# A change to a kernel

A Trainium2 kernel in raw Bass. Each change is traced through the code before it is run; then its result is given, and at the end why.

## The inputs

From the reference program:

~~~python
D_MODEL = 1024
BATCH = 1
SEQ = 512
DEPTH = 2
N_MIXERS = 2
EPS = 1e-6
NEG_INF = -1e30
FORCE_SCORE = 1e9
N_HEADS = 16
HEAD_DIM = 64
N_KV_GROUPS = 4
HEADS_PER_GROUP = N_HEADS // N_KV_GROUPS
ATTN_WIDTH = N_HEADS * HEAD_DIM
KV_WIDTH = N_KV_GROUPS * HEAD_DIM
CMP_BLOCK = 32
CMP_STRIDE = 16
CMP_HIDDEN = 256
SEL_BLOCK = 64
SEL_TOPK = 16
WINDOW = 512
Q_BLOCK = 64
NSA_IN = ATTN_WIDTH + 6 * KV_WIDTH + 3 * N_HEADS + ATTN_WIDTH
SSM_WIDTH = D_MODEL
SSM_GROUP = 16
SSM_GROUPS = SSM_WIDTH // SSM_GROUP
SSM_STATE = 64
SCAN_CHUNK = 128
DT_MIN = 1e-3
DT_MAX = 1e-1
DEPTH_2 = 1
RET_HEADS = 4
RET_DK = 128
RET_DV = 256
RET_CHUNK = 128
GLA_HEADS = 4
GLA_DK = 128
GLA_DV = 256
GLA_RANK = 16
GLA_TAU = 16.0
GLA_LOG_GATE_MIN = -1.0
GLA_CHUNK = 64
SWA_Q_HEADS = 16
SWA_KV_HEADS = 4
SWA_HEAD_DIM = 64
SWA_WINDOW = 128
N_BRANCH = 3
BRANCH_WIDTH = RET_HEADS * RET_DV
D_FF = -(-8 * D_MODEL // (3 * 256)) * 256
NORM_EPS = 1e-6
GN_EPS = 1e-5
D_IN = sum(IN_SPLITS)
def setup_inputs(seed=0):
    out = dict(first_inputs(seed))
    for name, value in second_inputs(seed + 1).items():
        if name != "x":
            out[name + "_2"] = value
    return out
def setup_inputs(seed=0):
    import zlib
    import numpy as np
    out = dict(_drawn_inputs(seed))
    spreads = {}
    factors = {'l0_norm': 4.169,
     'l0_cmp_k_pe': 8.0,
     'l0_cmp_v_pe': 8.0,
     'l1_norm': 5.293,
     'l1_lambda_re': 8.0,
     'l1_b_re': 2.787,
     'l1_b_im': 2.768,
     'l1_c_re': 2.811,
     'l1_c_im': 2.799,
     'ret_norm_b_2': 5.272,
     'attn_sinks_2': 5.125}
    for name, (base, spread) in spreads.items():
        noise = np.random.default_rng([zlib.crc32(name.encode()), seed]).standard_normal(out[name].shape)
        drawn = base * np.exp(spread * noise) if base else spread * noise
        out[name] = __import__('jax').numpy.asarray(drawn.astype(out[name].dtype))
    for name, factor in factors.items():
        out[name] = (out[name] * factor).astype(out[name].dtype)
    return out
~~~

## The kernel

This version passes the check below. Parts that the changes do not touch are left out, as marked.

~~~python
from collections import deque
from contextlib import ExitStack
import numpy as np
import concourse.bass as bass
from concourse import mybir
F32 = mybir.dt.float32
F32R = mybir.dt.float32r
U32 = mybir.dt.uint32
ALU = mybir.AluOpType
ACT = mybir.ActivationFunctionType
AX = mybir.AxisListType.X
S = 512
# ... lines 13 to 23 left out
class Events:
# ... lines 25 to 35 left out
    def up(self, sem, *names):
        return self._step(sem, 1, names)
# ... lines 38 to 42 left out
    def now(self, sem):
        n = self.count.get(sem, 0)
        return (self.handle(sem), n) if n else (None, 0)
    def at(self, *name):
        if self.known is None:
            return None, 0
        sem, n = self.known[name]
        return (self.handle(sem), n) if n else (None, 0)
class Passed:
    def __init__(self, engine):
        self.engine = engine
        self.done = {}
    def wait_ge(self, handle, n):
        if handle is not None and self.done.get(handle, 0) < n:
            self.done[handle] = n
            self.engine.wait_ge(handle, n)
# ... lines 59 to 62 left out
        self.of = {}
        self.before = {}
# ... lines 65 to 67 left out
        self.of[key] = i
# ... lines 69 to 73 left out
class Plan:
# ... lines 75 to 77 left out
        self.tiles = {}
        self.bank = Rota(8)
# ... lines 80 to 98 left out
    def piece(self, name, at, lo, n, split=True):
# ... lines 100 to 103 left out
        self.tiles[key] = (src, K, M)
# ... lines 105 to 123 left out
        at = [self.piece(w, (col,), 0, 1024) for w, col in keys]
# ... lines 125 to 147 left out
        self.tiles[key] = (src, K, 128)
# ... lines 149 to 669 left out
        keys, at = self.leading([("w_fg", 0), ("w_fu", 0)], "h3")
# ... lines 671 to 773 left out
    def gla(self):
# ... lines 775 to 787 left out
        for h in range(4):
# ... lines 789 to 801 left out
            for n in range(7):
                self.bank.take(("gv", h, n))
                self.step("gla_st", h, n)
                self.bank.give(("gv", h, n))
# ... lines 806 to 808 left out
            for i in range(2):
                self.bank.take(("go", h, i))
            self.step("gla_o", h)
            for i in range(2):
                self.bank.give(("go", h, i))
            self.tick(2)
            for e in range(2):
                self.bank.take(("gt", h, e))
            self.step("gla_t", h)
            self.tick()
            for e in range(2):
# ... lines 820 to 822 left out
                self.bank.give(("gt", h, e))
# ... lines 824 to 912 left out
def tensor(c, pe):
    on = Passed(pe)
    up, at, now, bank, before = c.ev.up, c.ev.at, c.ev.now, c.banked, c.before
    plan = c.plan
    PE = "pe_banked"
    def mm(key, i, base, k0, k1, ends):
# ... lines 919 to 924 left out
        for k in range(k0, k1):
            cols = slice((k - base) * M, (k - base + 1) * M)
# ... lines 927 to 935 left out
    def pair(keys, pieces):
        src = plan.tiles[keys[0]][0]
        hi, lo = c.moving[src]
        for k in range(KT):
            cols = slice(k * 128, k * 128 + 128)
# ... lines 941 to 952 left out
    def mm_half(key, i, k0, k1, a):
        src, K, M = plan.tiles[key]
        cut = slice(a * 256, a * 256 + 256)
# ... lines 956 to 961 left out
        for k in range(k0, k1):
            cols = slice((k - k0) * 128, (k - k0) * 128 + 128)
# ... lines 964 to 981 left out
    def lead(keys, pieces, k, a):
        hi, lo = c.moving[plan.tiles[keys[0]][0]]
        cols, cut = slice(k * 128, k * 128 + 128), slice(a * 256, a * 256 + 256)
# ... lines 985 to 1003 left out
    def tok(keys, i, j, n, kper, src):
# ... lines 1005 to 1007 left out
        for t, key in enumerate(keys):
# ... lines 1009 to 1011 left out
            rows = slice(t * 128, t * 128 + 128)
            for kk in range(kper):
                k = j * kper + kk
                cols = slice(kk * n, kk * n + n)
# ... lines 1016 to 1024 left out
    def tok_twin(keys, i, j, src):
# ... lines 1026 to 1028 left out
        for t in range(4):
# ... lines 1030 to 1032 left out
            rows = slice(t * 128, t * 128 + 128)
            for kk in range(4):
                k = j * 4 + kk
                cols = slice(kk * 256, kk * 256 + 256)
# ... lines 1037 to 1063 left out
    def vecs():
        on.wait_ge(*at("ident"))
    def gate_t():
# ... lines 1067 to 1069 left out
        for t in range(4):
            m = pe.transpose(b[:, t * 48:t * 48 + 48], c.gT[:, t * 128:t * 128 + 128], c.ident[0:48, 0:48])
# ... lines 1072 to 1109 left out
    def soft_in(r):
# ... lines 1111 to 1114 left out
        for j in range(4):
            x = pe.transpose(b[:, j * 128:j * 128 + 128], c.pcT[:, r, j * 128:j * 128 + 128], c.ident[:, :])
        x.then_inc(*up(PE, ("cq", r)))
    def cmp_t(r):
# ... lines 1119 to 1121 left out
        for j in range(4):
            x = pe.transpose(b[:, j * 128:j * 128 + 128], c.sC[:, j * 128:j * 128 + 128], c.ident[:, :])
# ... lines 1124 to 1143 left out
    def nc(u):
        t, a, j = plan.units[u]
        for i, part in enumerate(plan.nsa_parts(j)):
            b = bank(("p", u, i))
            on.wait_ge(*before(plan.bank, ("p", u, i)))
            for m, (br, k) in enumerate(part):
                on.wait_ge(*at("pn", u, br))
                x = pe.transpose(b[:, m * 128:m * 128 + 128], c.P(u)[:, br, k * 128:k * 128 + 128], c.ident[:, :])
            x.then_inc(*up(PE, ("p", u, i)))
    def nd(u):
        t, _, j = plan.units[u]
        g2, r = t // 4, t % 4
        q = slice(j * 128, j * 128 + 128)
# ... lines 1157 to 1186 left out
    def prep_wt(b, i, hf):
# ... lines 1188 to 1190 left out
        for q in range(4):
            x = pe.transpose(k[:, q * 128:q * 128 + 128],
                             c.WT[i][:, 4 * hf + q, :, :].rearrange("p k n -> p (k n)"), c.ident[:, :])
        x.then_inc(*up(PE, ("wt", b, i, hf)))
    def rsS():
# ... lines 1196 to 1198 left out
        for t in range(4):
            for a in range(2):
                x = pe.matmul(b[a * 64:a * 64 + 64, t:t + 1], c.rs[:, :].rearrange("p (n s) -> p s n", s=8)[:, 2 * t + a, :],
                              c.ident[:, 0:1], start=True, stop=True)
        x.then_inc(*up(PE, ("rsS",)))
    def rows(b):
        for i in range(2):
# ... lines 1206 to 1208 left out
            for g in range(8):
                x = pe.transpose(u[:, g * 64:g * 64 + 64], c.Z[:, 8 * i + g, :, :].rearrange("p s n -> p (s n)"),
                                 c.ident[0:64, 0:64])
# ... lines 1212 to 1225 left out
    def outputs(b):
        CA, T = c.mCA[b % 2], c.mT[b % 2]
        halves = [slice(0, 64), slice(64, 128)]
# ... lines 1229 to 1232 left out
        for q in range(4):
            cols = slice(q * 128, q * 128 + 128)
            for i in range(2):
                for side in range(2):
                    p, h = q + 4 * i, side ^ i
                    pe.matmul(ys[i][halves[side], cols], c.U[b][:, 2 * p + h, :], T[:, 2 * p + h, :],
                              start=(q == 0), stop=False, skip_group_check=True)
        on.wait_ge(*at("xs", b))
        for q in range(4):
            cols = slice(q * 128, q * 128 + 128)
            for part in range(2):
                for i in range(2):
                    for side in range(2):
                        p, h = q + 4 * i, side ^ i
                        x = pe.matmul(ys[i][halves[side], cols], c.Xs[b % 2][halves[h], part, p, :],
                                      CA[halves[h], part, p, 1:9, :].rearrange("p k n -> p (k n)"),
                                      start=False, stop=(part == 1), skip_group_check=True)
                    if (q, part) == (3, 1):
                        x.then_inc(*up(PE, ("y", b, i)))
    def turned(b):
        for i in range(2):
            y = bank(("yt", b, i))
            on.wait_ge(*before(plan.bank, ("yt", b, i)))
            on.wait_ge(*at("Yo", b, i))
            for k in range(8):
                x = pe.transpose(y[:, k * 64:k * 64 + 64], c.Yo[:, i, k, :, :, :].rearrange("p q h n -> p (q h n)"),
                                 c.ident[0:64, 0:64])
            x.then_inc(*up(PE, ("yt", b, i)))
    def rsT():
        b = bank("rsT")
        on.wait_ge(*before(plan.bank, "rsT"))
        on.wait_ge(*at("rst"))
        for t in range(4):
            x = pe.matmul(b[:, t:t + 1], c.rst[:, t * 128:t * 128 + 128], c.ident[:, 0:1], start=True, stop=True)
        x.then_inc(*up(PE, ("rsT",)))
    def ret_s(u):
        h, kt = u // 4, u % 4
        W = S - 128 * kt
        b = bank(("rs", u))
        on.wait_ge(*before(plan.bank, ("rs", u)))
        on.wait_ge(*at("rq", h))
        on.wait_ge(*at("rk", h))
        pe.matmul(b[:, 0:W], c.rk[:, h, kt * 128:kt * 128 + 128], c.rq[:, h, kt * 128:S], start=True, stop=True).then_inc(
            *up(PE, ("rs", u)))
    def ret_p(u):
        h, kt = u // 4, u % 4
        W = S - 128 * kt
        on.wait_ge(*at("sT", u))
        on.wait_ge(*at("w_rv"))
        for e in range(2):
            if kt == 0:
                on.wait_ge(*before(plan.bank, ("ro", h, e)))
            col = h * 256 + e * 128
            x = pe.matmul(bank(("ro", h, e))[:, kt * 128:S], c.rv[:, kt, col:col + 128], c.sT[u % 3][:, 0:W],
                          start=(kt == 0), stop=(kt == 3))
        x.then_inc(*up(PE, ("rp", u)))
    def head_inv(gen, eps, dst):
        b = bank(("hi", gen))
        on.wait_ge(*before(plan.bank, ("hi", gen)))
        on.wait_ge(*at("hq", gen))
        pe.matmul(b, c.ones[:, :], c.sqb[plan.sqb.of["hq", gen, 0]], start=True, stop=True).then_inc(
            *up(PE, ("hi", gen), ("freed", ("hq", gen, 0))))
    def gla_z(h):
        b = bank(("gz", h))
        on.wait_ge(*before(plan.bank, ("gz", h)))
        on.wait_ge(*at("al"))
        on.wait_ge(*at("ga"))
        pe.matmul(b, c.al[:, h * 128:h * 128 + 128], c.ga[:, :], start=True, stop=True).then_inc(*up(PE, ("gz", h)))
    def gla_kd(h):
        b = bank(("gk", h))
        on.wait_ge(*before(plan.bank, ("gk", h)))
        on.wait_ge(*at("gta", h))
        for t in range(4):
            x = pe.transpose(b[:, t * 128:t * 128 + 128], c.ta[:, t * 128:t * 128 + 128], c.ident[:, :])
        x.then_inc(*up(PE, ("gk", h)))
    def gla_s(h):
        b = bank(("gs", h))
        q, k = c.gq[h % 2], c.gk[h % 2]
        on.wait_ge(*before(plan.bank, ("gs", h)))
        on.wait_ge(*at("gkinv", h))
        for n in range(8):
            p, t = 64 * (n % 2), n // 2
            x = pe.matmul(b[p:p + 64, t * 64:t * 64 + 64], k[:, n * 64:n * 64 + 64], q[:, n * 64:n * 64 + 64],
                          start=True, stop=True)
        x.then_inc(*up(PE, ("gs", h)))
    def gla_st(h, n):
        b = bank(("gv", h, n))
        p, t = 64 * (n % 2), n // 2
        on.wait_ge(*before(plan.bank, ("gv", h, n)))
        on.wait_ge(*at("kd", h))
        on.wait_ge(*at("w_gv"))
        pe.matmul(b[:, 0:256], c.kd[p:p + 64, t, :], c.gv[p:p + 64, t, h * 256:h * 256 + 256], start=True,
                  stop=True).then_inc(*up(PE, ("gv", h, n)))
    def gla_o(h):
        q = c.gq[h % 2]
        halves = [slice(0, 64), slice(64, 128)]
        for i in range(2):
# ... lines 1330 to 1353 stand in the diff
        halves = [slice(0, 64), slice(64, 128)]
        on.wait_ge(*at("sq", t))
        on.wait_ge(*at("sk", t // 4))
        for jj in range(2):
            b = [bank(("ws", u + a, jj)) for a in range(2)]
            for a in range(2):
                on.wait_ge(*before(plan.bank, ("ws", u + a, jj)))
            for j in (2 * jj, 2 * jj + 1):
                k0, W = c.span[j]
                col = (j % 2) * 256
                x = [pe.matmul(b[a][:, col:col + W], c.wq[halves[a], t, j * 128:j * 128 + 128],
                               c.wk[halves[a], t // 4, k0:k0 + W], start=True, stop=True) for a in range(2)]
            x[1].then_inc(*up(PE, ("ws", u, jj), ("ws", u + 1, jj)))
    def wc(u):
        on.wait_ge(*at("wn", u))
        for i in range(2):
            b = bank(("wp", u, i))
            on.wait_ge(*before(plan.bank, ("wp", u, i)))
            for n, (j, k) in enumerate(c.blocks[4 * i:4 * i + 4]):
                x = pe.transpose(b[:, n * 128:n * 128 + 128], c.Ps[u % 3][:, j, k * 128:k * 128 + 128], c.ident[:, :])
            x.then_inc(*up(PE, ("wp", u, i)))
    def wd(u):
        t = u // 2
        o = bank(("wo", t))
        on.wait_ge(*before(plan.bank, ("wo", t)))
        for i in range(2):
            on.wait_ge(*at("pTs", u, i))
            on.wait_ge(*at("pTs", u + 1, i))
        on.wait_ge(*at("w_sv"))
        for n, (j, k) in enumerate(c.blocks):
            nb, kt = c.span[j][1] // 128, c.span[j][0] // 128 + k
            for a in range(2):
                g = 2 * (t // 4) + a
                x = pe.matmul(o[a * 64:a * 64 + 64, j * 128:j * 128 + 128], c.wv[:, kt, g * 64:g * 64 + 64],
                              c.pTs[(u + a) % 4][:, n, :], start=(k == 0), stop=(k == nb - 1), skip_group_check=True)
        x.then_inc(*up(PE, ("wd", u), ("wd", u + 1)))
    walk(plan, dict(warm=warm, mm=mm, pair=pair, mm_half=mm_half, total_half=total_half, lead=lead, sum_h3=sum_h3, tok=tok, tok_twin=tok_twin, rsS=rsS, rows=rows, total=total, hold=hold, fence=fence, cmp_end=cmp_end,
                    vecs=vecs, gate_t=gate_t, cmp_w1=cmp_w1, cmp_out=cmp_out,
                    cmp_scores=cmp_scores, soft_in=soft_in, cmp_t=cmp_t, na=na, nc=nc, nd=nd, prep_k=prep_k, prep_wt=prep_wt,
                    states=states, outputs=outputs, turned=turned, rsT=rsT, ret_s=ret_s, ret_p=ret_p,
                    head_inv=head_inv, gla_z=gla_z, gla_kd=gla_kd, gla_s=gla_s, gla_st=gla_st, gla_o=gla_o, gla_t=gla_t,
                    ws=ws, wc=wc, wd=wd))
def walk(plan, steps):
    for name, *rest in plan.order:
        if name in steps:
            steps[name](*rest)
def scalar(c, act):
    on = Passed(act)
    up, at, now, bank, before = c.ev.up, c.ev.at, c.ev.now, c.banked, c.before
    plan = c.plan
    DID = "act_did"
    held = [None]
    def copy(o, i, **k):
        return act.activation(o, i, ACT.Copy, **k)
    def table(name):
        if held[0] != name:
            act.preload_act_table_set(name)
            held[0] = name
    def split(i):
        n = plan.pieces[i][3]
        q = plan.ring[i]
        on.wait_ge(*at("raw", i))
        if i in plan.ringbefore:
            on.wait_ge(*at("used", plan.ringbefore[i]))
        if i in plan.own:
            free_after("fence", 5)
        copy(c.whi[q][:, 0:n], c.raw[i % RR][:, 0:n]).then_inc(*up(DID, ("whi", i)))
    def free_after(name, *rest):
        on.wait_ge(*at(name, *rest, "pe_banked"))
        on.wait_ge(*at(name, *rest, "dve_did"))
        on.wait_ge(*at(name, *rest, "pool_did"))
    def fence(n):
        c.ev.stand(("fence", n), DID)
    def cmp_end():
        c.ev.stand(("cmp_end",), DID)
    def square(gen, k, acc, first):
        g = c.square_scale[gen](k)
        on.wait_ge(*at(*c.square_of[gen](k)))
        if first:
            if gen in c.acc_before:
                on.wait_ge(*at("total", c.acc_before[gen]))
# ... lines 1435 to 1447 left out
    def inv_half(gen, a):
# ... lines 1449 to 1454 left out
        on.wait_ge(*now(DID))
        table("exp_and_others")
        act.activation(dst, dst, ACT.Exp, scale=-0.5).then_inc(*up(DID, ("inv", gen, a)))
    def ev_half(gen, key, a):
        k = key[1]
        cut = slice(a * 256, a * 256 + 256)
# ... lines 1461 to 1473 left out
    def inv(gen, eps, scale, dst):
# ... lines 1475 to 1480 left out
        on.wait_ge(*now(DID))
# ... lines 1482 to 1504 left out
    def cmp_hid(i):
# ... lines 1506 to 1509 left out
        on.wait_ge(*now(DID))
# ... lines 1511 to 1524 left out
    def ev_q(key):
        b, t = bank(key), key[1]
        on.wait_ge(*at("tile", key))
        for a in range(2):
            half = slice(a * 64, a * 64 + 64)
            x = copy(c.qs[half, t, a, :], b[half, :], scale=-0.125)
        x.then_inc(*up(DID, ("qhi", t)))
    def ev_ksw(key):
# ... lines 1533 to 1535 left out
        for a in range(2):
            half, other = slice(a * 64, a * 64 + 64), slice(64 - a * 64, 128 - a * 64)
# ... lines 1538 to 1545 left out
    def cmp_scores(t):
        r, g2 = t % 4, t // 4
        for a in range(2):
            rows = slice(32 * (2 * g2 + a), 32 * (2 * g2 + a) + 32)
# ... lines 1550 to 1569 left out
    def prep_b(b):
# ... lines 1571 to 1574 left out
        for i in range(2):
            for h in range(2):
                half = slice(h * 64, h * 64 + 64)
# ... lines 1578 to 1647 left out
    def ev_su(key):
# ... lines 1649 to 1653 left out
        for t in (2 * i, 2 * i + 1):
            for a in range(2):
                half = slice(a * 64, a * 64 + 64)
# ... lines 1657 to 1665 left out
    def outputs(b):
        for i in range(2):
# ... lines 1668 to 1670 left out
            for side in range(2):
                half, h = slice(side * 64, side * 64 + 64), side ^ i
# ... lines 1673 to 1701 left out
    def rst():
# ... lines 1703 to 1706 left out
        on.wait_ge(*now(DID))
# ... lines 1708 to 1718 left out
    def ev_rows(key):
        name, m, t = key
        dst = c.gv
# ... lines 1722 to 1746 left out
    def head_inv(gen, eps, dst):
# ... lines 1748 to 1755 left out
        on.wait_ge(*now(DID))
# ... lines 1757 to 1764 left out
    def gla_z(h):
# ... lines 1766 to 1770 left out
        on.wait_ge(*now(DID))
        act.activation(c.tb[:, :], c.tb[:, :], ACT.Exp, scale=-1.0).then_inc(*up(DID))
        on.wait_ge(*now(DID))
        table("natural_log")
        act.activation(c.tb[:, :], c.tb[:, :], ACT.Ln, bias=c.ones[:, 0:1]).then_inc(*up(DID, ("tb0", h)))
    def gla_free(h):
        on.wait_ge(*at("gk", h))
        on.wait_ge(*at("St", h, 6))
# ... lines 1779 to 1787 left out
    def gla_kd(h):
        on.wait_ge(*at("gk", h))
        if h:
            on.wait_ge(*at("gv", h - 1, 6))
        copy(c.kd[:, :, :].rearrange("p t d -> p (t d)"), bank(("gk", h))).then_inc(
            *up(DID, ("kd", h), ("freed", ("gk", h))))
    def gla_o(h):
        table("natural_log")
        r = c.gst[:, h, :]
        for t in range(4):
            on.wait_ge(*at("go", h, t // 2))
            x = act.activation(c.ghr[:, t, :], bank(("go", h, t // 2))[:, (t % 2) * 256:(t % 2) * 256 + 256], ACT.Square,
                               accum_out=r[:, t:t + 1])
        x.then_inc(*up(DID))
        on.wait_ge(*now(DID))
        act.activation(r, r, ACT.Ln, bias=c.epst[:, 0:1], scale=1.0 / 256).then_inc(*up(DID))
        on.wait_ge(*now(DID))
# ... lines 1805 to 1855 left out
    def split_h3(k, a):
        cut = slice(a * 256, a * 256 + 256)
# ... lines 1858 to 1886 left out
def vector(c, dve):
    on = Passed(dve)
    up, at, now, bank, before = c.ev.up, c.ev.at, c.ev.now, c.banked, c.before
# ... lines 1890 to 1892 left out
    def tt(o, a, b, op, *names):
        on.wait_ge(*now(DID))
        dve.tensor_tensor(o, a, b, op).then_inc(*up(DID, *names))
    def ts(o, a, s1, op, s2=None, op2=None, *names):
        on.wait_ge(*now(DID))
# ... lines 1898 to 1964 left out
    def cmp_out(i):
# ... lines 1966 to 1970 left out
        for a in range(2):
            half = slice(a * 64, a * 64 + 64)
            x = dve.tensor_tensor(c.kcl[half, :, a, :], kc[half, :, :], c.kch[half, :, a, :].bitcast(F32), S_)
        x.then_inc(*up(DID, ("kcl",), ("freed", ("cmp", 0))))
    def ev_q(key):
        b, t = bank(key), key[1]
        on.wait_ge(*at("qhi", t))
        for a in range(2):
            half, other = slice(a * 64, a * 64 + 64), slice(64 - a * 64, 128 - a * 64)
            x = dve.scalar_tensor_tensor(c.qs[other, t, a, :], b[half, :], -0.125, c.qs[half, t, a, :].bitcast(F32), M, S_)
        x.then_inc(*up(DID, ("q", t), ("freed", key)))
    def ev_ksw(key):
# ... lines 1983 to 1985 left out
        for a in range(2):
            half = slice(a * 64, a * 64 + 64)
            x = dve.tensor_tensor(c.kl[half, i, g2, a, :], b[half, :], c.kh[half, i, g2, a, :].bitcast(F32), S_)
        x.then_inc(*up(DID, ("k", n), ("freed", key)))
    def soft_in(r):
# ... lines 1991 to 1996 left out
        on.wait_ge(*now(DID))
        dve.tensor_reduce(c.cs[:, 0, :], s3, axis=AX, op=ALU.max).then_inc(*up(DID))
        tt(s3, s3, c.cs[:, 0, :].unsqueeze(2).broadcast_to([128, 16, 32]), S_, ("sCs", r))
    def soft_out(r):
# ... lines 2001 to 2003 left out
        on.wait_ge(*now(DID))
        dve.tensor_reduce(c.cs[:, 1, :], s3, axis=AX, op=ALU.add).then_inc(*up(DID))
        on.wait_ge(*now(DID))
# ... lines 2007 to 2029 left out
        one = len(plan.score_banks(u)) == 1
# ... lines 2031 to 2082 left out
    def prep(part):
# ... lines 2084 to 2119 left out
        else:
# ... lines 2121 to 2123 left out
            on.wait_ge(*now(DID))
# ... lines 2125 to 2134 left out
    def prep_b(b):
        p8 = slice(8 * b, 8 * b + 8)
# ... lines 2137 to 2145 left out
    def rotated(o, x, w, n, y, i, b, step, *names):
        p8 = slice(8 * b, 8 * b + 8)
# ... lines 2148 to 2155 left out
    def prep_ca(b, i, n):
# ... lines 2157 to 2162 left out
        if (i, n) == (1, 2):
            on.wait_ge(*now(DID))
# ... lines 2165 to 2217 left out
    def states(b):
        R, wre, wim, xt, xs, D0 = c.Rt[:, b], c.wre, c.wim, c.xt, c.Xs[b % 2], c.D0
        p8 = slice(8 * b, 8 * b + 8)
        vr, vi = [bank(("v", b, i)).rearrange("p (q n) -> p q n", q=8) for i in range(2)]
        on.wait_ge(*at("mag8"))
        on.wait_ge(*now(DID))
# ... lines 2224 to 2232 left out
        for x in (wre, wim):
            fl = x[:, :, :].rearrange("p q n -> p (q n)")
            on.wait_ge(*now(DID))
# ... lines 2236 to 2331 left out
    def ret_out(h, e):
# ... lines 2333 to 2340 left out
        on.wait_ge(*now(DID))
# ... lines 2342 to 2346 left out
    def ev_g(key):
        h = key[1] % 4
        if h >= 2 and key[1] < 4:
            on.wait_ge(*at("go", h - 2, 1))
# ... lines 2351 to 2354 left out
    def gla_in():
        dve.memset(c.At[:, :, :], 0.0).then_inc(*up(DID, ("At0",)))
# ... lines 2357 to 2364 left out
    def gla_dec(h):
        q, k = c.gq[h % 2][:, :], c.gk[h % 2][:, :]
        t3 = c.tb[:, :].rearrange("p (n s) -> p n s", s=64)
        on.wait_ge(*now(DID))
# ... lines 2369 to 2377 left out
    def gla_s(h):
        on.wait_ge(*at("gs", h))
        on.wait_ge(*at("tri"))
        if h:
            on.wait_ge(*at("go", h - 1, 1))
        on.wait_ge(*at("At0"))
        dve.copy_predicated(c.At[:, :, :], c.mk[:, :, :].bitcast(U32),
                            bank(("gs", h))[:, 0:256].rearrange("p (t i) -> p t i", t=4)).then_inc(
            *up(DID, ("At", h), ("freed", ("gs", h))))
    def gla_st(h, n):
        b = bank(("gv", h, n))
        on.wait_ge(*at("gv", h, n))
        names = [("St", h, n), ("freed", ("gv", h, n))]
        if n == 0:
            if h:
                on.wait_ge(*at("go", h - 1, 1))
            dve.tensor_copy(c.St[:, 0, :], b[:, 0:256]).then_inc(*up(DID, *names))
        else:
            on.wait_ge(*at("St", h, n - 1))
            on.wait_ge(*at("cd", h))
            dve.scalar_tensor_tensor(c.St[:, n, :], c.St[:, n - 1, :], c.cd[:, n:n + 1], b[:, 0:256], M, A_).then_inc(
                *up(DID, *names))
    def gla_o(h):
        on.wait_ge(*at("gr", h))
        if h:
            on.wait_ge(*at("gt", h - 1, 1))
        for i in range(2):
            r = c.gst[:, h, 2 * i:2 * i + 2].unsqueeze(2).broadcast_to([128, 2, 256])
            dve.tensor_tensor(c.go[:, 2 * i:2 * i + 2, :], bank(("go", h, i)).rearrange("p (t e) -> p t e", t=2), r, M).then_inc(
                *up(DID, ("gon", h, i), ("freed", ("go", h, i))))
    def gla_out(h, e):
        k = 2 * h + e
        on.wait_ge(*at("gt", h, e))
        on.wait_ge(*at("gate", ("w_gg", k)))
        dve.scalar_tensor_tensor(c.of[:, k, :], bank(("gt", h, e)), c.g_gla[:, k:k + 1], c.of[:, k, :], M, M).then_inc(
            *up(DID, ("gx", k), ("freed", ("gt", h, e))))
# ... lines 2414 to 2462 left out
    def wb(u):
# ... lines 2464 to 2466 left out
        on.wait_ge(*now(DID))
# ... lines 2468 to 2479 left out
    def resid_half(gen, k, a):
        Y = c.mg if gen == "o2" else c.fy
        cut = slice(a * 256, a * 256 + 256)
# ... lines 2483 to 2485 left out
    def split_h3(k, a):
        hi, lo = c.moving["h3"]
        cut = slice(a * 256, a * 256 + 256)
# ... lines 2489 to 2520 left out
def gpsimd(c, gp):
    on = Passed(gp)
    up, at, now = c.ev.up, c.ev.at, c.ev.now
# ... lines 2524 to 2535 left out
    def early():
# ... lines 2537 to 2539 left out
        for a in range(2):
            o = 64 - a * 64
            on.wait_ge(*now(DID))
            gp.memset(c.kl[o:o + 64, :, :, a, :].bitcast(F32), 0.0).then_inc(*up(DID, *([("kl0",)] if a else [])))
        gp.memset(c.Bd[:, :, :, :], 0.0).then_inc(*up(DID, ("Bd0",)))
    def nsa_in():
        on.wait_ge(*at("cmp_pe"))
        on.wait_ge(*now(DID))
# ... lines 2548 to 2602 left out
    def rot(o, a0, a1, op, *names):
        on.wait_ge(*now(DID))
# ... lines 2605 to 2629 left out
def sync(c, sp):
    on = Passed(sp)
    land, at = c.ev.land, c.ev.at
    plan, I = c.plan, c.ins
# ... lines 2634 to 2651 left out
    def consts():
        get(c.vecs[:, 0:11, :], I["vecs"], "vecs")
        get(c.valid, I["c_valid"], "valid")
        get(c.ident[:, :], I["c_ident"], "ident")
# ... lines 2656 to 2740 left out
    def send(k, a):
        cut = slice(a * 256, a * 256 + 256)
# ... lines 2743 to 2752 left out
        self.at = at
# ... lines 2754 to 2759 left out
        at = self.at
# ... lines 2761 to 2763 left out
class Core:
# ... lines 2765 to 2774 left out
    def always(self, r):
# ... lines 2776 to 2790 left out
        self.ones, self.ident = r.take("ones", [128, 128]), r.take("ident", [128, 128])
# ... lines 2792 to 2860 left out
        r.at = max(r.at, self.freed_at_attention_end)
# ... lines 2862 to 2870 left out
    def branches(self, r):
        self.Bh, self.Bl = r.take("Bh", [128, 8, S], F32R), r.take("Bl", [128, 8, S], F32R)
        self.mg, self.of = r.take("mg", [128, 8, S]), r.take("of", [128, 8, S])
# ... lines 2874 to 2884 left out
        self.gv = a.take("gv", [128, 4, 1024])
        self.ga, self.al = a.take("ga", [16, S]), a.take("al", [16, 512])
        self.kd = a.take("kd", [128, 4, 128])
        self.St = a.take("St", [128, 7, 256])
        self.At, self.mk = a.take("At", [128, 4, 64]), a.take("mk", [128, 4, 64])
        self.rm = a.take("rm", [128, S])
        self.ta, self.tb, self.tc = [a.take(f"gt{i}", [128, S]) for i in range(3)]
        self.cd = a.take("cd", [128, 8])
        self.go = a.take("go", [128, 4, 256])
# ... lines 2894 to 2925 left out
        one = lambda k: 1.0
# ... lines 2927 to 2939 left out
        at = self.P_AT[u % 8]
# ... lines 2941 to 3009 left out
    at = np.concatenate([[0], np.cumsum([512, 512, 1024, 1024, 512, 512, 1024, 1024, 16, 1024, 256, 256, 3072])])
# ... lines 3011 to 3043 left out
    def tiles(w, M=128):
# ... lines 3045 to 3098 left out
~~~

## The check

Each version is built for the chip and then run in the instruction-level simulator with its race detector on. The run must end, and the outputs must be finite and agree with the reference within bounds. A version can fail by a data race, a semaphore race, a deadlock, NaN or inf, wrong values, a read of memory that it has not written, or a refusal by the build. The simulator fills memory that was never written with NaN and refuses most reads of bytes that still belong to an earlier tile.

## Change 1, to the kernel above

~~~diff
--- before.py
+++ after.py
@@ -1330,24 +1330,31 @@
             on.wait_ge(*before(plan.bank, ("go", h, i)))
         on.wait_ge(*at("At", h))
         o = [bank(("go", h, t // 2))[:, (t % 2) * 256:(t % 2) * 256 + 256] for t in range(4)]
-        for t in range(4):
+        for t in (0, 2, 1, 3):
             for p in range(2):
-                pe.matmul(o[t][halves[p], :], c.At[halves[p], t, :], c.gv[halves[p], t, h * 256:h * 256 + 256],
+                pe.matmul(o[t][halves[p ^ (t // 2)], :], c.At[halves[p], t, :], c.gv[halves[p], t, h * 256:h * 256 + 256],
                           start=(t % 2 == 0), stop=(t == p == 0), skip_group_check=True)
-        for n in range(1, 8):
+        for n in (1, 2, 3, 5, 4, 7, 6):
             t, p = n // 2, n % 2
             on.wait_ge(*at("St", h, n - 1))
-            x = pe.matmul(o[t][halves[p], :], q[:, n * 64:n * 64 + 64], c.St[:, n - 1, :],
+            x = pe.matmul(o[t][halves[p ^ (t // 2)], :], q[:, n * 64:n * 64 + 64], c.St[:, n - 1, :],
                           start=False, stop=True, skip_group_check=True)
-            if n % 4 == 3:
+            if n in (3, 6):
                 x.then_inc(*up(PE, ("go", h, n // 4)))
     def gla_t(h):
+        halves = [slice(0, 64), slice(64, 128)]
         for e in range(2):
-            b = bank(("gt", h, e))
             on.wait_ge(*before(plan.bank, ("gt", h, e)))
-            for t in range(4):
-                on.wait_ge(*at("gon", h, t // 2))
-                x = pe.transpose(b[:, t * 128:t * 128 + 128], c.go[:, t, e * 128:e * 128 + 128], c.ident[:, :])
+            on.wait_ge(*at("gon", h, 0))
+            for t in range(2):
+                pe.transpose(bank(("gt", h, e))[:, t * 128:t * 128 + 128], c.go[:, t, e * 128:e * 128 + 128], c.ident[:, :])
+        on.wait_ge(*at("gon", h, 1))
+        for e in range(2):
+            for t in (2, 3):
+                for p in range(2):
+                    o = t * 128 + (1 - p) * 64
+                    x = pe.transpose(bank(("gt", h, e))[:, o:o + 64], c.go[halves[p], t, e * 128:e * 128 + 128],
+                                     c.ident[halves[p], halves[p]])
             x.then_inc(*up(PE, ("gt", h, e)))
     def ws(u):
         t = u // 2
~~~

### Trace

1. The hunk, line by line.
 - `gla_o`, At matmuls: t order becomes 0, 2, 1, 3. The output half becomes `halves[p ^ (t // 2)]`. This touches banks ("go",h,0) and ("go",h,1).
 - `gla_o`, state matmuls: n order becomes 1, 2, 3, 5, 4, 7, 6, with the same half swap. The increment sits at n = 3 and n = 6.
 - `gla_t`: a new local `halves`. The bank waits for e = 0 and 1 come first, and t = 0, 1 are transposed whole after gon(h,0).
 - `gla_t`, second part: after gon(h,1), t = 2, 3 are transposed as two 64-partition pieces each, into columns o = t*128 + (1-p)*64 of bank ("gt",h,e), with `c.ident[halves[p], halves[p]]`. The increment stays once per e.

2. At matmuls by hand.
 - t=0: p=0 reads rows 0-63 and writes go0 partitions 0-63; p=1 reads rows 64-127 and writes go0 partitions 64-127.
 - t=2: p=0 reads rows 0-63 and writes go1 partitions 64-127; p=1 reads rows 64-127 and writes go1 partitions 0-63.
 - t=1 repeats the halves of t=0 in columns 256-511 of go0; t=3 repeats those of t=2 in go1.
 - Do two row tiles meet in one bank and quadrant? go0 lower gets only rows 0-63, go0 upper only rows 64-127, go1 upper only rows 0-63, go1 lower only rows 64-127. Each bank half keeps one row tile among these eight.
 - Is a crossed position (row 0, column 64) legal? `outputs` already uses it: `ys[i][halves[side], cols]` with `halves[h]`, h = side ^ i.

3. Accumulate bits. `start=(t % 2 == 0)` fires at t=0 for both halves of go0 and at t=2 for both halves of go1. Could a start clear a sum already under way? t=1 comes after both starts in go0, and t=3 after both in go1. The PSUM page of the Trainium skill says that a first matmul clears a bank on the quadrants written. Columns 256-511 therefore have clear bits when t=1 and t=3 write without start, so they overwrite. The state matmuls then add. This closes.

4. State matmuls.
 - n=1: t0, upper half. n=2: t1, lower. n=3: t1, upper.
 - n=5: t2, p=1, lower half of go1. This matches the place of chunk 5 from step 2.
 - n=4: t2, upper. n=7: t3, lower. n=6: t3, upper. All match; chunk 0 has no earlier state.
 - Waits: n=5 waits St(h,4), and n=4 needs the earlier St(h,3). n=7 waits St(h,6), and n=6 needs St(h,5). All seven `gla_st` steps are queued before `gla_o` in the plan, so no new cycle arises.
 - Increments: n=3 gives ("go",h,0) because 3//4 = 0; n=6 gives ("go",h,1) because 6//4 = 1. n=6 is the last in issue order, and the TensorE page says that matmuls complete in program order. The increment therefore covers n=7, and the readers of `go(h-1,1)` that overwrite `At` and `St` stay safe.

5. Rows swapped inside go1: who cares about the token order? ScalarE squares each partition of the bank into `r[:, t:t + 1]`, a sum for that partition. VectorE multiplies the same partition by that r: `c.gst[:, h, 2 * i:2 * i + 2]`. Both follow the permuted row, so the normalisation is unaffected. The order is restored only in `gla_t`.

6. `gla_t` values and shapes. Partition half p of `c.go[:, t]`, t = 2 or 3, holds chunk 1-p. The output columns are t*128 + (1-p)*64.
 - t=2, p=0: columns 320-383. t=2, p=1: columns 256-319.
 - t=3, p=0: columns 448-511. t=3, p=1: columns 384-447.
 - Input is [64,128], identity [64,64], output [128,64]. The identity diagonal block sits on the same partitions as the input. The shape agrees with `gate_t`, whose [48,128] input uses a 48 by 48 identity. K=64 at partition 64 with 128 output partitions also appears in `gla_st`. The values are right if the writes land.

7. `gla_t` ordering. gon(h,0) precedes t = 0, 1 and gon(h,1) precedes t = 2, 3. Could taking the wait for e=1 before the increment for e=0 deadlock? The plan takes both banks before the step and gives them only afterwards, so the earlier holder of the e=1 bank cannot depend on gt(h,0). `x.then_inc` stays inside the e loop, and x is t=3, p=1, the last of that e. VectorE overwrites `c.go` for the next head after gt(h-1,1), which covers all of them.

8. Which array tiles write ("gt",h,e) in the second part? For e=0, t=2:
 - p=0 contracts rows 0-63 and writes all 128 partitions, columns 320-383.
 - p=1 contracts rows 64-127 and writes all 128 partitions, columns 256-319.
 Both use one bank and all four quadrants, they are adjacent in the queue, and no wait stands between them. Is queue order enough? The PSUM page quotes AWS that different row tiles cannot access one PSUM bank at the same time and that software must synchronise them. It reports that two such writes into one bank and quadrant raise the collision error at 4 or more fp32 columns; here there are 64. The TensorE page says that small-K matmuls in distinct row groups run concurrently, starting about 4 ns apart. Disjoint columns do not help, since the bank and quadrant together are the unit.

9. Does anything close that? `gla_st` alternates row halves but takes a fresh bank for each n. `ws` uses `b[a]`, one bank per row half. In `outputs`, the Xs matmuls keep a single h for each bank half. Step 2 has the same property. None of the printed row-tiled pairs writes one bank and quadrant from two row halves, so the new transposes introduce a first. The pair recurs for t=3, for e=1 and for every head: p=1 of t=2 is followed by p=0 of t=3 in the same bank, and all eight row-tiled transposes of a head are exposed.

10. Weighing. Values, flags, waits and semaphore counts all close. No new memory is read: `c.ident` and `c.go` are written before use, and the shapes are legal. The one fault is the p=0 / p=1 transposes of `gla_t`, which put two row tiles into one bank and quadrant with nothing ordering them. The forecast is a PSUM bank conflict first met at head 0, t=2, e=0. The doubt is whether the simulator models overlap between two TensorE instructions; if it takes them as serial, the version passes.

Verdict before the run: it fails with a data race (chance of passing: 39 in 100).

### Result

The version failed with a data race.

~~~text
PsumBankConflict: PSUM bank conflict (core 0): PE WRITE(bank5) and the earlier PE WRITE(bank5) both use PSUM bank 5, partitions 0-31, and nothing orders them: the earlier instruction is PE instruction #4778 and engine PE is only synchronized with PE instructions through #4749. PSUM collision: two Tensor Engine matmuls from different row tiles (stationary operands at SBUF partitions 0 and 64, tiling mode 64x128) write the same PSUM bank quadrant (partitions 0-127 and 0-127) without ordering. The PE array runs different row tiles of one tiling mode concurrently; on trn2 this is NRT error 1004 (PSUM_COLLISION) at 4 or more fp32 columns per matmul and silently wrong sums at 1-2 columns.
Prior Instruction I-5641 :  PE Matmult wait:S[dve_did]>=858 out=[dt.float32@bank5_set+320:[[512, 128], [1, 64]]] in=[dt.float32@ident_70_set:[[128, 64], [1, 64]], dt.float32@go_220_set+512:[[1024, 64], [1, 128]]] start_tensor_calc=True stop_tensor_calc=True is_transpose=True tile_size=(64, 128) tile_position=(0, 0) 
Current Instruction I-5642 :  PE Matmult out=[dt.float32@bank5_set+256:[[512, 128], [1, 64]]] in=[dt.float32@ident_70_set+8256:[[128, 64], [1, 64]], dt.float32@go_220_set+66048:[[1024, 64], [1, 128]]] start_tensor_calc=True stop_tensor_calc=True is_transpose=True tile_size=(64, 128) tile_position=(64, 0) 
~~~

## Trying a fix

Step 8 found this: I-5641 is its t=2, p=0 transpose (stationary partition 0, offset 320), I-5642 its p=1 (partition 64, offset 256), both in bank 5. One repair is a single row tile: contract all 128 rows and select each half by `c.ident` columns.

~~~diff
--- before.py
+++ after.py
@@ -1354,6 +1354,6 @@
                 for p in range(2):
                     o = t * 128 + (1 - p) * 64
-                    x = pe.transpose(bank(("gt", h, e))[:, o:o + 64], c.go[halves[p], t, e * 128:e * 128 + 128],
-                                     c.ident[halves[p], halves[p]])
+                    x = pe.matmul(bank(("gt", h, e))[:, o:o + 64], c.go[:, t, e * 128:e * 128 + 128],
+                                  c.ident[:, halves[p]], start=True, stop=True)
             x.then_inc(*up(PE, ("gt", h, e)))
     def ws(u):
~~~

Every write to a gt bank now uses the full 128-row array, so queue order suffices. Column j of the result is row 64p+j of `c.go`, the same permutation back. `start=True` clears bits only, and no matmul accumulates in this bank, so earlier columns survive. The instruction and semaphore counts stay. The remaining risks are fp32 rounding through an ordinary matmul, already used with `c.ident` in `rsS`, and a hidden fault after head 0. Chance of passing: 90 in 100.

The patched version passed the check.

The run confirms the patch with the rewritten `gla_o`; the patched version was not run on a chip. It cures the fault: each write of `gla_t` now contracts all 128 rows, so no two row tiles meet, and no wait is added. It gives up the 64-row pieces and replaces those transposes by ordinary fp32 matmuls. The printed lines show no other place to mend.

## Why change 1 failed

Row tiles of one tiling mode run concurrently, and software must order their writes to a PSUM bank and quadrant; the PSUM page of the Trainium skill gives this rule, and disjoint columns do not lift it. Before the change each transpose in `gla_t` took all 128 partitions of `c.go`, so only one row tile wrote the bank. A chip would be harmed: the page records error 1004 at 4 or more fp32 columns.

The trace in hindsight. The forecast before the run was right, and step 8 decided it. The doubt of step 10 is settled: the race detector reports two TensorE writes from different row tiles of one tiling mode to one PSUM bank and quadrant when nothing orders them. The patched version keeps the rewritten `gla_o`, so in the simulator the values and flags of steps 2 to 5 hold. Of step 6 the pass bears out the column map; it does not test the 64-row shapes, which the patch replaced.

Step 9's "None of the printed row-tiled pairs writes one bank and quadrant from two row halves" holds for the lines printed. One statement in step 1 is false: "The bank waits for e = 0 and 1 come first". In the diff each bank wait stands at the head of its own pass of the first e loop, so the wait for e=1 follows the t = 0, 1 transposes of e=0. It still precedes the increment for e=0, as step 7 says, and the verdict does not rest on it. Step 4 rests its claim on the printed plan, where the seven `gla_st` steps precede `gla_o`.

To carry over. When a full transpose or matmul is split by input partitions into row tiles, of 64 rows here, check whether pieces from different row tiles of one tiling mode write one PSUM bank and quadrant; queue order and disjoint columns do not order them, so a completion wait or an explicit drain, separate banks or quadrants, or one row tile for all the pieces (here a contraction over all the rows) is needed.
